# A change to a kernel

A Trainium2 kernel in raw Bass. Each change is traced through the code before it is run; then its result is given, and at the end why.

## The inputs

From the reference program:

~~~python
D_MODEL = 1024
BATCH = 1
SEQ = 512
DEPTH = 2
DEC_BATCH = 8
DEC_SEQ = 1
PAST_LEN = 2048
PAGE_SIZE = 128
N_A_LAYERS = DEPTH // 2
N_B_LAYERS = DEPTH - N_A_LAYERS
GROUP_CH = 16
N_GROUPS = D_MODEL // GROUP_CH
STATE_P = 64
DT_MIN = 0.001
DT_MAX = 0.1
N_HEADS = 16
HEAD_NOPE = 64
HEAD_ROPE = 32
HEAD_V = 64
KV_RANK = 256
Q_RANK = 384
ROPE_BASE = 10000.0
Q_BLOCK = 128
D_FF = 2816
FFN_RES = 0.5
EPS = 1e-6
NEG_BIG = -1e30
kernel_name = "yoco_s5_mla_macaron_step"
~~~

The reference program's inputs, by name, type and shape:

~~~text
x_prompt: float32 [1, 512, 1024]
x_sample: float32 [8, 1, 1024]
state_s5_re: float32 [1, 8, 64, 64]
state_s5_im: float32 [1, 8, 64, 64]
cache_ckv: float32 [160, 128, 256]
cache_kpe: float32 [160, 128, 32]
page_table: int32 [8, 16]
ffn_norm: float32 [2, 2, 1024]
ffn_w_gate: float32 [2, 2, 1024, 2816]
ffn_w_up: float32 [2, 2, 1024, 2816]
ffn_w_down: float32 [2, 2, 2816, 1024]
mix_norm: float32 [2, 1024]
s5_a_re: float32 [1, 64, 64]
s5_a_im: float32 [1, 64, 64]
s5_log_dt: float32 [1, 64]
s5_b_re: float32 [1, 64, 64, 16]
s5_b_im: float32 [1, 64, 64, 16]
s5_c_re: float32 [1, 64, 16, 64]
s5_c_im: float32 [1, 64, 16, 64]
s5_d: float32 [1, 1024]
s5_w_glu_v: float32 [1, 1024, 1024]
s5_w_glu_g: float32 [1, 1024, 1024]
mla_w_dq: float32 [1, 1024, 384]
mla_q_norm: float32 [1, 384]
mla_w_uq: float32 [1, 384, 16, 96]
mla_qn_norm: float32 [1, 64]
mla_qr_norm: float32 [1, 32]
mla_w_o: float32 [1, 1024, 1024]
kv_in_norm: float32 [1024]
kv_w_dkv: float32 [1024, 288]
kv_c_norm: float32 [256]
kv_kpe_norm: float32 [32]
kv_w_uk: float32 [256, 16, 64]
kv_w_uv: float32 [256, 16, 64]
~~~

## The kernel

This version passes the check below. Parts that the changes do not touch are left out, as marked.

~~~python
import math
from contextlib import ExitStack
import numpy as np
import concourse.bass as bass
from concourse import mybir
F32 = mybir.dt.float32
F32R = mybir.dt.float32r
I32 = mybir.dt.int32
BF16 = mybir.dt.bfloat16
ALU = mybir.AluOpType
ACT = mybir.ActivationFunctionType
AX = mybir.AxisListType
P = 128
D = 1024
KD = D // P
SEQ = 512
NB = 8
# ... lines 18 to 31 left out
QP = 4
# ... lines 33 to 36 left out
DQ = DN + DR
# ... lines 38 to 70 left out
GROUPS = ((0, 1, 2, 3), (4, 5, 6, 7), (8, 9, 10))
# ... lines 72 to 172 left out
        self.before = [max((m for m in range(n) if self.buf[m] == self.buf[n]), default=None) for n in range(self.n)]
# ... lines 174 to 195 left out
def yoco_step(nc, inp, out):
# ... lines 197 to 202 left out
    with ctx:
# ... lines 204 to 225 left out
        with ExitStack() as s:
            yo, yso = take(s, ("yo", [P, 4, D], F32), ("yso", [NB, D], F32))
# ... lines 228 to 276 left out
        ps = ctx.enter_context(nc.psum_tensor("ps", [P, 8, 512], F32))
# ... lines 278 to 303 left out
        bnat = tmpc[:, 0].rearrange("p r (n c) -> p r n c", c=GC)
        lam, lam_l, fac = prm(8, 2), prm(2, 2), prm(10, 2)
        lam_r, lam_i, fac_r, fac_i = (prm(8 + i) for i in range(4))
        hfirst = (h0[:, 0:HF, :], h0[:, HF:2 * HF, :])
        def wb(k):
            return wb2[:, :, :] if k % 3 == 2 else wba[:, k % 3]
        def plane(j):
            return bp[:, :, j, :, :].rearrange("p t r s -> p r t s")
        uv = cb[2][:, :, :].rearrange("p g r -> p (g r)")[:, 0:RT * NH * DV].rearrange("p (t m) -> p t m", t=RT)
        pb = ta[:, 0, 0:KB]
        pbT = ta[:, 1, 0:NQ * P].rearrange("p (m q) -> p m q", m=NQ)
        kbT = tb[:, 0, 0:4 * P].rearrange("p (g k) -> p g k", g=4)
        of = sq[:, 0, 0:NH // 2 * NB].rearrange("p (i b) -> p i b", b=NB)
        olat = sq[:, 1, 0:RT * NB * NH].rearrange("p (r b h) -> p r b h", r=RT, b=NB)
        ident = cst[:, C_ID:C_ID + P]
        cosT, sinT = cst[:, C_COS:C_COS + TOK], cst[:, C_SIN:C_SIN + TOK]
        w_in = [sem("w_in0"), sem("w_in1")]
        w_hi, w_lo, w_used = sem("w_hi"), sem("w_lo"), sem("w_used")
        x_in = [sem(f"x_in{j}") for j in range(5)]
        c_in, g_in, p_in, g_zero, filled = sem("c_in"), sem("g_in"), sem("p_in"), sem("g_zero"), sem("filled")
        id_in, gf_in, x_free = sem("ident_in"), sem("ffn_gain_in"), sem("x_free")
        g_tr, g_rdy, x_tr, x_upd, sq_rdy, ss_done = (sem(n) for n in ("g_tr", "g_rdy", "x_tr", "x_upd", "sq_rdy", "ss_done"))
        std_rdy, rstd_rdy, rb_rdy = sem("std_rdy"), sem("rstd_rdy"), sem("rb_rdy")
        xn_rdy, xh_rdy, xl_rdy = sem("xn_rdy"), sem("xh_rdy"), sem("xl_rdy")
        f_sig, f_g, f_u, f_t, f_h, f_hi, f_lo, g_sig = (sem(n) for n in ("f_sig", "f_g", "f_u", "f_t", "f_h", "f_hi", "f_lo", "g_sig"))
        m_zero, d_o2, t_in = sem("mla_zero"), sem("dec_o_head"), sem("trig_in")
        dch, ach, gch = sem("dch"), sem("ach"), sem("gch")
        pa, pd = sem("par_act"), sem("par_dve")
        s_in, s_s0, s_tr, s_u, s_z, s_w, s_e, s_ls, s_bb, s_bp, s_ctc, s_sb = (sem("s5_" + n) for n in (
            "in", "state_in", "tr", "u", "param_sb", "prepared", "param_ps", "lam_cols", "bb", "bp", "c_powers", "copied"))
        s_wb, s_x, s_xe, s_sc, s_sn, s_tp, s_ct, s_yp, s_ysp, s_y1, s_y2 = (sem("s5_" + n) for n in (
            "wb", "x", "x_sb", "scan", "sample", "taps_used", "ct", "y_ps", "ys_ps", "y", "y_sq"))
        s_kd, s_y3, s_y4, s_q5, s_q6, s_q7, s_fp, s_fe, s_fo = (sem("s5_" + n) for n in (
            "taps_d", "y_arg", "y_sig", "ys_out", "ys_hi", "ys_lo", "fin_ps", "fin", "fin_out"))
        k_ev, k_n, k_rot, k_rdy, k_ch, k_cl, k_op, k_oe, k_out = (sem("kv_" + n) for n in (
            "copied", "norm", "rot", "rdy", "hi", "lo", "out_ps", "out_sb", "out"))
        q_c, q_p, q_ev, q_ss, q_sd, q_rs, q_rb, q_ro, q_rot, q_rdy = (sem("q_" + n) for n in (
            "down", "tile", "copied", "ss", "std", "roots", "rb", "roped", "rot", "rdy"))
        l_in, l_tr, l_ev, l_q, l_qe, l_pe, l_s, l_rdy = (sem("lat_" + n) for n in (
            "in", "tr", "ev", "q", "q_sb", "qpe", "snew", "rdy"))
        a_k, a_ke, a_v, a_ve, a_mk, a_s, a_m, a_e, a_p, a_t, a_te, a_to, a_o, a_oh, a_ol, a_kp = (sem("att_" + n) for n in (
            "k", "k_sb", "v", "v_sb", "mask", "s", "max", "exp", "p", "tr", "tr_a", "tr_d", "o", "oh", "ol", "kpe"))
        a_qs = [sem("att_qs0"), sem("att_qs1")]
        d_in, d_kin = [sem(f"dec_in{j}") for j in range(3)], [sem(f"pool_in{j}") for j in range(3)]
        d_uv, d_pt, d_t, d_ta, d_td, d_s, d_m, d_e, d_pt2, d_pe, d_o, d_oe, d_rt, d_w, d_we, d_ws, d_wp, d_l, d_fin, d_of, d_oh, d_ol = (
            sem("dec_" + n) for n in ("uv", "pt", "tr", "tr_a", "tr_d", "s", "max", "exp", "p_tr", "p_sb", "o", "o_sb", "rows",
                                      "logw", "w", "w_norm", "w_ps", "lat_ps", "fin", "of", "oh", "ol"))
# ... lines 351 to 356 stand in the diff
        z_seed, z_p5, z_u2, z_sg, z_h = s_ctc, s_sb, s_wb, s_x, s_sc
        now = {"hi": 8, "lo": 2, "used": 4, "up": 1, "xh": 8, "xl": 1, "xf": 10, "ev": 1, "ps": 1, "ph": 1, "hh": 1, "hl": 8, "sum": 11,
               "add": 8, "seed": 8, "p5": 3, "u2": 16, "sg": 16, "h": 8, "in": (IN_0, IN_0)}
        ZB = {}
        for f_, sv_ in SEV.items():
            ZB[f_] = dict(now)
            for what, n_ in sv_.counts().items():
                now[what] = (now[what][0] + n_[0], now[what][1] + n_[1]) if what == "in" else now[what] + n_
        UPD = {"load": 0, "half": 8, "ffn00": 16, "glu": 24, "ffn01": 32, "ffn10": 40, "wo": 48, "ffn11": 56}
        SQ = {"load": 0, "ffn00": 8, "glu": 16, "ffn01": 24, "c": 32, "kp": 34, "ffn10": 35, "dq": 43, "wo": 46}
        HID = {"ffn00": 0, "ffn01": NF, "ffn10": 2 * NF, "ffn11": 3 * NF}
        NORM = {"ffn00": 1, "s5": 2, "ffn01": 3, "kv": 4, "ckv": 5, "mla": 6, "ffn11": 7}
        GEN = {"ffn00": 0, "glu": 8, "ffn01": 16, "kv": 24, "ffn10": 32, "mla": 40, "ffn11": XQ + QT}
        GAIN = {"ffn00": G_FFN[0][0], "s5": G_MIX[0], "ffn01": G_FFN[0][1], "kv": G_KV, "ffn10": G_FFN[1][0],
                "mla": G_MIX[1], "ffn11": G_FFN[1][1]}
        NEXT = {"ffn01": "kv", "ffn10": "mla"}
        XN = {"glu": 0}
        XF = {"glu": 0, "kv": KD - 1, "wo": 2 * (KD - 1)}
        LAYER = {"ffn00": (0, 0), "ffn01": (0, 1), "ffn10": (1, 0), "ffn11": (1, 1)}
        KV = at["kv"]
        DQ0, UQ0, PR0, WO0 = at["dq"], at["uq"], at["quad"], at["wo"]
        def halves(ap):
            return ap.rearrange("p (h t) -> p h t", h=2)
        def banks(b, rows=P):
            return ps[0:rows, b:b + 2, 0:HALF]
        def pieces(cuts, size=QTR):
            got = []
            for t in range(-(-TOK // size)):
                a, e = t * size, min(t * size + size, TOK)
                for n, (lo, hi) in enumerate(cuts):
                    if max(a, lo) < min(e, hi):
                        got.append((t, max(a, lo), min(e, hi), n, max(a, lo) - lo))
            return got
        HALVES, SPLIT = pieces([(0, HALF), (HALF, TOK)]), pieces([(0, SEQ), (SEQ, TOK)])
        def raw_of(name, n):
            sv = SEV[name]
            buf = rw[:, sv.load[n] % 2, :]
            if sv.kind[n][0] == "down":
                _, c, d = sv.kind[n]
                k = 2 * len(GROUPS[c])
                return buf[:, 0:k * 4 * P].rearrange("p (k m) -> p k m", k=k)[:, :, d % 4 * P:d % 4 * P + P]
            pair = buf.rearrange("p (a k m) -> p a k m", a=2, k=KD)
            if sv.kind[n][0] == "plain":
                _, f, mat = sv.kind[n]
                return pair[:, mat, :, f % 2 * P:f % 2 * P + P]
            _, p, j = sv.kind[n]
            if j in (1, 2, 5):
# ... lines 404 to 424 left out
        LAST = len(GROUPS) - 1
        def hid(name, c):
            if c == LAST and name in NEXT:
# ... lines 428 to 430 left out
        T0, T1_ = slice(0, HALF), slice(HALF, TOK)
        C_A, C_E, C_B = 4, 6, 0
        def down_bank(name, c, d):
            return 2 if d % 2 == 0 else 0 if name == "ffn11" and c == LAST else C_E
        DEC = slice(HP * (NQ - 1), P)
# ... lines 436 to 549 left out
        def _(sp):
# ... lines 551 to 590 left out
            def load_seven(name, i):
# ... lines 592 to 598 left out
                if kind[0] == "pair":
                    cols = slice(2 * kind[1] * P, 2 * (kind[1] + 1) * P)
                    for mat, w in enumerate(("ffn_w_gate", "ffn_w_up")):
                        sp.dma_start(rw[:, i % 2, 2 * D * mat:2 * D * (mat + 1)].rearrange("p (k m) -> p k m", k=KD),
                                     inp[w][l, h].rearrange("(k p) f -> p k f", p=P)[:, :, cols]).then_inc(z_in[i % 2], 16)
# ... lines 604 to 622 left out
            for t in range(KD):
                if t >= 2:
                    sp.wait_ge(s_tp, t - 1)
                for g in range(P // GC if t < 2 else P // GC // 2):
                    rows = slice(GC * g, GC * g + GC)
# ... lines 628 to 650 left out
            for j in range(2, NH // 4):
                load(UQ0 + j, (UQ0 + j) % 2, uq[:, :, j * 4 * DQ:(j + 1) * 4 * DQ], QT, 4 * DQ)
            ukd = inp["kv_w_uk"].rearrange("(t p) h d -> p t (h d)", p=P)
            uvd = inp["kv_w_uv"].rearrange("(t p) h d -> p t (h d)", p=P)
            def load_quad(q):
                n, par = PR0 + q, (PR0 + q) % 2
                sp.wait_ge(w_lo, n - 1)
                for o, src in ((0, ukd), (2 * RT, uvd)):
                    sp.dma_start(raw[par][:, o * P:(o + 2 * RT) * P].rearrange("p (t m) -> p t m", t=RT),
                                 src[:, :, 2 * q * P:2 * (q + 1) * P]).then_inc(w_in[par], 16)
            wo = inp["mla_w_o"][0].rearrange("(k p) f -> p k f", p=P)
            load_quad(0)
            load_quad(1)
            def nope_rows(i):
                for h in range(2):
                    sp.dma_start(qs[0:DN, 2 * (i % 2) + h, :], qq[DN * h:DN * h + DN, i, 0:SEQ]).then_inc(a_qs[i % 2], 16)
            def rope_rows(i):
                sp.wait_ge(q_rdy, i // 2 + 1)
                for h in range(2):
                    r0 = DN * h + DR * (i % 2)
                    sp.dma_start(qs[DN:DQ, 2 * (i % 2) + h, :], qq[r0:r0 + DR, NH // 2 + i // 2, 0:SEQ]).then_inc(a_qs[i % 2], 16)
            number, caches = page_loader(sp, d_in, range(SP_PG), range(SP_PG - 1))
            sp.wait_ge(q_ev, NQT)
            nope_rows(0)
            sp.wait_ge(q_ss, NQT)
            for j in range(4):
                sp.dma_start(kk[DN:DQ, j, :], kpT[DN:DQ, 0:SEQ]).then_inc(a_kp, 16)
            nope_rows(1)
            rope_rows(0)
            rope_rows(1)
            for i in range(2, NH // 2):
                if i % 2 == 0 and i // 2 + 1 < NH // 4:
                    load_quad(i // 2 + 1)
                elif i % 2 == 0:
                    load(WO0, WO0 % 2, wo[:, :, 0:P], KD)
                sp.wait_ge(a_s, (i - 1) * NSS)
                nope_rows(i)
                rope_rows(i)
                if i - 2 < AHEAD:
                    number(i - 2)
            load(WO0 + 1, (WO0 + 1) % 2, wo[:, :, P:2 * P], KD)
            caches()
            sp.wait_ge(d_o, NB - 2)
            sp.dma_start(uv[:, :, :], uvd).then_inc(d_uv, 16)
            for d in range(2, KD - 2):
                load(WO0 + d, (WO0 + d) % 2, wo[:, :, d * P:d * P + P], KD)
            sp.wait_ge(d_ol, 1)
            load_seven("ffn11", 0)
# ... lines 699 to 711 stand in the diff
        def _(act):
            own = Chain(act, ach)
            run = nc.scalar.activation
            act.dma_start(cst[:, 0:P], inp["consts"][:, 0:P]).then_inc(id_in, 16)
            act.dma_start(cst[:, P:C_COS], inp["consts"][:, P:C_COS]).then_inc(c_in, 16)
            act.dma_start(cst[:, C_ST:C_COLS], inp["consts"][:, C_ST:C_COLS]).then_inc(c_in, 16)
            act.dma_start(cst[0:NG, C_COS:C_COS + D], inp["consts"][0:NG, C_GRP:C_ALL]).then_inc(c_in, 16)
            for r, nm_ in enumerate(("re", "im")):
                act.dma_start(prm(r), inp[f"s5_a_{nm_}"][0]).then_inc(p_in, 16)
            act.dma_start(prm(2)[:, 0:1], inp["s5_log_dt"][0].rearrange("(g a) -> g a", a=1)).then_inc(p_in, 16)
            act.dma_start(pt[:, :], inp["page_table"].rearrange("b (g a) -> a (b g)", a=1)).then_inc(d_pt, 16)
            def hi(n, par_, width=None):
                if isinstance(n, int) and n >= total:
                    return
                size = slots.nk[n] * P if width is None else width
                act.wait_ge(w_in[par_], slots.arrived(n))
                if n >= 2:
                    act.wait_ge(w_used, n - 1)
                run(wh[par_][:, 0:size], raw[par_][:, 0:size], ACT.Copy).then_inc(w_hi, 1)
            def his(n, width=None):
                hi(n, n % 2, width)
            def his_q(n):
                act.wait_ge(w_in[n % 2], slots.arrived(n))
                act.wait_ge(w_used, n - 1)
                for part in query_cols(n % 2):
                    last = run(part(wh), part(raw, True), ACT.Copy)
                last.then_inc(w_hi, 1)
            def hi_loop(n0, i, step, size):
                par_ = n0 % 2
                act.wait_ge(w_in[par_], i * (8 * step) + slots.arrived(n0))
                act.wait_ge(w_used, i * step + (n0 - 1))
                run(wh[par_][:, 0:size], raw[par_][:, 0:size], ACT.Copy).then_inc(w_hi, 1)
            def square(tick, par_, src, upd):
                act.wait_ge(upd[0], upd[1])
                if not (isinstance(tick, int) and tick < 2):
                    act.wait_ge(ss_done, tick - 1)
                run(sq[0:src.shape[0], par_, 0:TOK], src, ACT.Square).then_inc(sq_rdy, 1)
            def std(tick, width, n):
                act.wait_ge(ss_done, tick)
                run(sd[:, 0:QTR], ps[:, 4, 0:QTR], ACT.Sqrt, bias=epsc[:, 0:1], scale=1.0 / width).then_inc(std_rdy, 1)
            def high(name, k):
                g = GAIN[name]
                run(xh[:, k, :], x[:, k, :], ACT.Copy, scale=gain[:, g + k:g + k + 1]).then_inc(xh_rdy, 1)
            def high_freed(name, stage):
                for k in range(KD - 1):
                    act.wait_ge(x_free, XF[stage] + k + 1)
                    high(name, k)
            act.wait_ge(filled, 2)
# ... lines 760 to 787 left out
            def seven(name):
# ... lines 789 to 799 left out
                for c, group in enumerate(GROUPS):
                    apart = c == LAST and name in NEXT
                    for p in group:
# ... lines 803 to 823 left out
                            continue
                        g, u = gbuf(p), ubufs(p)
                        seven_hi(name, n0 + 2)
                        if r == 0:
                            act.wait_ge(z_used, Z["used"] + sv.done[n0 - 1])
                            act.wait_ge(z_ph, Z["ph"] + 2)
                            hidden_hi(0, 0)
                            operand(O_B22, 4)
                            operand(O_T4, 5)
                        for mat in range(2):
                            act.wait_ge(z_used, Z["used"] + sv.done[n0] - 1 + mat)
                            if r == 0:
                                act.wait_ge(z_ev, Z["ev"] + 4 * PLAIN - 1)
                            else:
                                act.wait_ge(z_h, Z["h"] + 3 * r)
                            run(ps[:, C_B + mat, T0], ps[:, C_A + mat, T0], ACT.Copy).then_inc(z_seed, 1)
                        if apart and p == group[-1]:
                            hidden_hi(p - 2, c)
                        seven_hi(name, n0 + 3)
                        if r == 0:
                            act.wait_ge(z_ph, Z["ph"] + 4)
                            hidden_hi(1, 0)
                        elif p > group[0] and not apart:
                            hidden_hi(p - 1, c)
                        for mat in range(2):
                            act.wait_ge(z_used, Z["used"] + sv.done[n0 + 1] - 1 + mat)
                            if mat == 0:
                                act.wait_ge(z_hl, Z["hl"] + 2 * (p - 1))
                            run(u[:, 1, :] if mat else g[:, 1, T1_], ps[:, C_E + mat, T0], ACT.Copy).then_inc(z_p5, 1)
                        seven_hi(name, n0 + 4)
                        if apart and p == group[-1]:
                            hidden_hi(p - 1, c)
                        for mat in range(2):
                            act.wait_ge(z_used, Z["used"] + sv.done[n0 + 2] - 1 + mat)
                            run(u[:, 0, :] if mat else g[:, 0, T1_], ps[:, C_B + mat, T0], ACT.Copy).then_inc(z_u2, 1)
                        seven_hi(name, n0 + 5)
                        act.wait_ge(z_used, Z["used"] + sv.done[n0 + 3] - 1)
                        run(g[:, 0, T0], ps[:, C_A, T0], ACT.Silu).then_inc(z_sg, 1)
                        seven_hi(name, n0 + 6)
                        seven_hi(name, n0 + 7)
                        seven_hi(name, n0 + 8)
                        act.wait_ge(z_add, Z["add"] + 4 * r + 3)
                        run(g[:, :, T1_], g[:, :, T1_], ACT.Silu).then_inc(z_sg, 1)
                        act.wait_ge(z_used, Z["used"] + sv.done[n0 + 6] - 1)
                        run(g[:, 1, T0], ps[:, C_B, T0], ACT.Silu, scale=-1.0).then_inc(z_sg, 1)
                    act.wait_ge(z_h, Z["h"] + 3 * (rounds(group[-1]) + 1))
                    hidden_hi(group[-1], c)
# ... lines 871 to 876 stand in the diff
                                his(AFTER[name])
                            act.wait_ge(x_upd, UPD[name] + d + 1)
                            high(NEXT[name], d)
                            square(SQ[name] + d, (SQ[name] + d) % 2, x[:, d, :], (x_upd, UPD[name] + d + 1))
                if name == "ffn10":
                    act.wait_ge(z_lo, Z["lo"] + sv.start[group[-1]] + 6)
# ... lines 883 to 888 stand in the diff
                run(sd[:, QTR:2 * QTR], ps[:, 5, 0:QTR], ACT.Sqrt, bias=epsc[:, 0:1], scale=1.0 / DR).then_inc(std_rdy, 1)
            def kv_out():
                act.wait_ge(k_op, 1)
                run(cko[:, :, 0:R], ps[:, 6:8, :].rearrange("p b (t r) -> p (b t) r", t=2), ACT.Copy)
                run(cko[:, :, R:R + DR], ps[:, 4, 0:4 * DR].rearrange("p (t r) -> p t r", t=4), ACT.Copy)
                run(cks[:, :], ps[0:NB, 5, 0:R + DR], ACT.Copy).then_inc(k_oe, 1)
            def ffn_first():
                std(SQ["load"] + KD, D, 5)
                his(2)
                act.wait_ge(pd, 1)
                run(prm(5), prm(3), ACT.Exp)
                run(prm(18), prm(10), ACT.Sin)
                run(prm(19), prm(17), ACT.Sin).then_inc(pa, 1)
                for half in range(2):
                    for f in range(HF * half, HF * half + HF):
                        n = 2 * f + KD * half
                        if n > 0:
                            his(n + 2)
                        act.wait_ge(f_g, f + 1)
                        run(tb[:, f % 2, :], ta[:, f % 2, :], ACT.Sigmoid).then_inc(f_sig, 1)
                        his(n + 3)
                        act.wait_ge(f_h, f + 1)
                        run(h0[:, f - HF * half, :], ta[:, f % 2, :], ACT.Copy).then_inc(f_hi, 1)
                        if f == 3:
                            param_rows()
                    for d in range(KD):
                        n = 2 * HF * (half + 1) + KD * half + d
                        if half == 0 or d < KD - 1:
                            his(n + 2)
                        if half == 0 and d == 3:
                            c_columns()
                        if half == 1:
                            square(SQ["ffn00"] + d, (SQ["ffn00"] + d) % 2, x[:, d, :], (x_upd, UPD["ffn00"] + d + 1))
                std(SQ["ffn00"] + KD, D, 5)
            def param_rows():
                act.wait_ge(s_e, 1)
                for dst, b_ in ((lamc[:, :, :, :], 4), (plane(6), 6)):
                    last = run(dst, ps[:, b_:b_ + 2, :].rearrange("p b (t r s) -> p r (b t) s", r=2, s=NS), ACT.Copy)
                last.then_inc(s_z, 1)
            def c_columns():
                act.wait_ge(s_e, 3)
                act.wait_ge(s_w, W_LAM)
                for h in range(2):
                    for r in range(2):
                        src = ps[0:NS, 4 + 2 * r:6 + 2 * r, :].rearrange("p b (n h c) -> p (b n) h c", h=2, c=GC)
                        last = run(c0[NS * h:NS * h + NS, r, :, :], src[:, :, h, :], ACT.Copy, scale=-1.0 if r else 1.0)
                last.then_inc(s_z, 1)
# ... lines 936 to 973 left out
            def out_matrices(t):
                act.wait_ge(s_ct, CT_0 if t == 2 else CT[t - 1])
                act.wait_ge(s_yp, t - 1)
                for h in range(2):
                    rows = slice(NS * h, NS * h + NS)
# ... lines 979 to 989 left out
            def sigmoid(t):
                act.wait_ge(s_y3, t + 2)
# ... lines 992 to 1001 left out
            act.wait_ge(s_y3, 1)
# ... lines 1003 to 1223 left out
        def _(dve):
            own = Chain(dve, dch)
            V = nc.vector
            tt, stt, ts, copy = V.tensor_tensor, V.scalar_tensor_tensor, V.tensor_scalar, V.tensor_copy
# ... lines 1228 to 1248 left out
            def rms(n, dst=rstd, cols=QTR):
                dve.wait_ge(std_rdy, n)
                V.reciprocal(dst[:, 0:cols], sd[:, 0:cols]).then_inc(rstd_rdy, 1)
            def rms_row(name, meanwhile=None):
# ... lines 1253 to 1256 left out
                own(copy(halves(rbc[:, :]), banks(6)))
# ... lines 1258 to 1262 left out
            own(copy(x[:, :, SEQ:TOK], ps[:, 5, 0:KD * NB].rearrange("p (k b) -> p k b", b=NB)))
            for k in range(KD):
                dve.wait_ge(x_tr, k + 2)
                copy(x[:, k, 0:SEQ], ps[:, (2, 3, 6, 7)[k % 4], :]).then_inc(x_upd, 1)
                if k == 1:
                    dve.wait_ge(g_tr, 1)
                    copy(gain[:, 0:32], ps[:, 0, 0:32]).then_inc(g_rdy, 1)
# ... lines 1270 to 1298 left out
            own(copy(gain[:, 32:G_ROWS], ps[:, 5, 32:G_ROWS]))
# ... lines 1300 to 1305 left out
            def seven(name):
# ... lines 1307 to 1373 left out
                for c, group in enumerate(GROUPS):
                    apart = c == LAST and name in NEXT
                    for p in group:
# ... lines 1377 to 1422 left out
                        if apart and p == group[-1]:
# ... lines 1424 to 1433 left out
                        dve.wait_ge(z_sg, Z["sg"] + 3 * r + 1)
                        dve.wait_ge(z_used, Z["used"] + sv.done[n0 + 3])
                        tt(g[:, 0, T0], ps[:, C_A + 1, T0], g[:, 0, T0], ALU.mult).then_inc(z_h, 1)
                        ahead(n0 + 4)
                        seven_lo(name, n0 + 6)
                        behind = r == 0 or p > group[0] and (not apart or p == group[-1])
                        for mat in range(2):
                            fifth = u[:, 1, :] if mat else g[:, 1, T1_]
                            dve.wait_ge(z_used, Z["used"] + sv.done[n0 + 4] - 1 + mat)
                            dve.wait_ge(z_p5, Z["p5"] + 2 * r + 1 + mat)
                            stt(fifth, ps[:, C_B + mat, T0], -1.0, fifth, ALU.mult, ALU.subtract).then_inc(z_add, 1)
                        seven_lo(name, n0 + 7)
                        if behind:
                            hidden_lo(p - 1, c, 0)
                        for mat in range(2):
                            second = u[:, 0, :] if mat else g[:, 0, T1_]
                            dve.wait_ge(z_used, Z["used"] + sv.done[n0 + 5] - 1 + mat)
                            dve.wait_ge(z_u2, Z["u2"] + 2 * r + 1 + mat)
                            tt(second, second, ps[:, C_E + mat, T0], ALU.add).then_inc(z_add, 1)
                        seven_lo(name, n0 + 8)
                        if behind:
                            hidden_lo(p - 1, c, 1)
                    left_over(group[-1])
                    for half in range(2):
                        hidden_lo(group[-1], c, half)
                    for d in range(KD):
                        n, bank = sv.down[c] + d, down_bank(name, c, d)
                        seven_lo(name, n + 2)
                        ahead(n)
                        if apart and d >= 2:
                            if d >= 3:
                                dve.wait_ge(ss_done, SQ[name] + d - 2)
                            add_squares(SQ[name] + d - 1)
                        xd = halves(x[:, d, :])
                        dve.wait_ge(z_used, Z["used"] + sv.done[n])
                        done = stt(xd, banks(bank), 0.5, xd, ALU.mult, ALU.add)
                        if c < LAST:
                            done.then_inc(z_up, 1)
                            continue
                        done.then_inc(x_upd, 1)
                        if apart and d == KD - 2:
                            los(AFTER[name])
                        if apart:
                            dve.wait_ge(x_upd, UPD[name] + d + 1)
                            low(NEXT[name], d, GEN[NEXT[name]] + d)
                        elif d >= 1:
                            seven_result(d - 1)
                if not apart:
# ... lines 1482 to 1489 stand in the diff
                    stt(halves(cT[:, k, :]), halves(ckf[:, k, :]), gain[:, G_C + k:G_C + k + 1], banks(6), ALU.mult, ALU.mult)
                stt(halves(kw[:, 0, :]), halves(kpf[:, :]), gain[:, G_KPE:G_KPE + 1], banks(4), ALU.mult, ALU.mult).then_inc(k_n, 1)
            def kv_rope():
                dve.wait_ge(k_n, 1)
                dve.wait_ge(t_in, 16)
                tt(kw[:, 1, :], kw[:, 0, :], cosT, ALU.mult)
                dve.wait_ge(k_rot, 1)
                own(tt(halves(kw[:, 2, :]), halves(sinT), banks(4), ALU.mult))
                tt(kpT[:, :], kw[:, 1, :], kw[:, 2, :], ALU.add).then_inc(k_rdy, 1)
            def ffn_first():
                rms_row("ffn00", lambda: los(2))
                for half in range(2):
                    for f in range(HF * half, HF * half + HF):
                        n, j = 2 * f + KD * half, f % 2
                        dve.wait_ge(w_used, n + 1)
                        tt(halves(ta[:, j, :]), banks(0), halves(rbc[:, :]), ALU.mult).then_inc(f_g, 1)
                        if n > 0:
                            los(n + 2)
                        dve.wait_ge(w_used, n + 2)
                        tt(halves(sq[:, j, :]), banks(2), halves(rbc[:, :]), ALU.mult).then_inc(f_u, 1)
                        dve.wait_ge(f_sig, f + 1)
                        tt(ta[:, j, :], ta[:, j, :], tb[:, j, :], ALU.mult).then_inc(f_t, 1)
                        dve.wait_ge(f_t, f + 1)
                        tt(ta[:, j, :], ta[:, j, :], sq[:, j, :], ALU.mult).then_inc(f_h, 1)
                        los(n + 3)
                        dve.wait_ge(f_hi, f + 1)
                        tt(h0[:, HF + f - HF * half, :], ta[:, j, :], h0[:, f - HF * half, :], ALU.subtract).then_inc(f_lo, 1)
                        if 1 <= f - HF < L:
                            input_power(f - HF)
                    for d in range(KD):
                        n = 2 * HF * (half + 1) + KD * half + d
                        if half == 0 and d == 0:
                            lambda_columns()
                            input_matrix()
                        xd = halves(x[:, d, :])
                        dve.wait_ge(w_used, n + 1)
                        stt(xd, banks(2 * (d % 2)), 0.5, xd, ALU.mult, ALU.add).then_inc(x_upd, 1)
                        if half == 0 or d < KD - 1:
                            los(n + 2)
                        if half == 1 and d < L - 1:
                            output_power(d + 1, tmpc[:, 0], tmpc[:, 1])
            def lambda_columns():
                dve.wait_ge(s_e, 2)
                for w in range(3):
                    for h in range(2):
                        for c, r, sign in ((0, 0, 1.0), (1, 1, 1.0), (2, 1, -1.0), (3, 0, 1.0)):
                            first = (2 * w + r) * NG + h
                            if w < 2 or c < 2:
# ... lines 1538 to 1601 left out
            def argument(t):
                dve.wait_ge(s_y2, t + 2)
                stt(tb[:, t % 2, 0:SEQ], tb[:, t % 2, 0:SEQ], 1.0, ps[:, Y_BANK[t], :], ALU.add, ALU.mult).then_inc(s_y3, 1)
# ... lines 1605 to 1610 left out
            def first_tiles(step):
# ... lines 1612 to 1615 left out
                elif step == 1:
                    dve.wait_ge(s_y2, 1)
                    stt(ysb, ysb, 1.0, ysa, ALU.add, ALU.mult).then_inc(s_y3, 1)
# ... lines 1619 to 1725 left out
            def values(q, part):
# ... lines 1727 to 1733 left out
                copy(vv[:, q % 2, 2 * part:2 * part + 2, :], ps[:, bank, :].rearrange("p (t m) -> p t m", t=2)).then_inc(a_ve, 1)
# ... lines 1735 to 1745 left out
            for k in range(4):
                for h in range(4):
                    last = copy(qpe[DR * k:DR * k + DR, :, k, Q_POS[h]:NH:4], qq[DR * h:DR * h + DR, NH // 2:NQT, SEQ:TOK].rearrange("p g b -> p b g"))
# ... lines 1749 to 1769 left out
            def probs(i, f):
# ... lines 1771 to 1776 left out
                copy(pT[:, h, c:c + w], ps[:, 4 + f % 2, 0:w]).then_inc(a_to, 1)
# ... lines 1778 to 1786 left out
            def turned(b, q):
# ... lines 1788 to 1790 left out
                copy(cbT[:, q // 4, (q % 4) * 512:(q % 4) * 512 + 512], ps[:, (0, 1, 7)[(b * 9 + q) % 3], :]).then_inc(d_td, 1)
# ... lines 1792 to 1823 left out
            for b in range(NB):
# ... lines 1825 to 1835 left out
                copy(pbT[:, :, :], ps[:, 4, :].rearrange("p (m q) -> p m q", m=NQ)).then_inc(d_pe, 1)
# ... lines 1837 to 1845 left out
            copy(mrow[:, :, :], ps[0:NB, 7, 0:P].rearrange("p (q h) -> p q h", q=NQ))
            own(copy(lrow[:, :, :], ps[0:NB, 7, P:2 * P].rearrange("p (q h) -> p q h", q=NQ)))
# ... lines 1848 to 1862 left out
            own(copy(nwt[:, :, :], ps[:, 7, NB * HP:2 * NB * HP].rearrange("p (b h) -> p b h", b=NB)))
# ... lines 1864 to 1874 left out
            for h in range(2):
                last = copy(of[DV * h:DV * h + DV, :, :],
# ... lines 1877 to 1901 left out
        def _(pe):
# ... lines 1903 to 1955 left out
                input_turns(k)
                if k == 1:
                    pe.wait_ge(gf_in, 16)
                    turn(ps[:, 0, 0:32], grow[0:32, :], 32).then_inc(g_tr, 1)
            pe.wait_ge(filled, 2)
            def dense(name, n, bank, k, src, first, last):
                h_, l_ = src
                cols = slice(k * P, k * P + P)
                for m, (w, srcs) in enumerate(((slot_h(name, n), (h_, l_)), (slot_l(name, n), (h_,)))):
                    for half in range(2):
                        for s, src_ in enumerate(srcs):
                            got = mm(ps[:, bank + half, T0], w[:, cols], src_[:, k, half * HALF:half * HALF + HALF],
                                     start=first and m == 0 and s == 0, stop=last and m == 1)
                return got
            def seven(name):
                sv, Z, U, S = SEV[name], ZB[name], UPD[name], SQ.get(name)
                last = {"ffn01": SQ["glu"], "ffn11": SQ["wo"]}.get(name)
                def plain(f, mat, ready=None, each=None):
                    n = 2 * f + mat
                    pe.wait_ge(z_lo, Z["lo"] + n + 1)
                    for k in range(KD):
                        if ready is not None:
                            pe.wait_ge(ready[0], ready[1] + k + 1)
                        got = dense(name, n, 2 * mat, k, (xh, xl), k == 0, k == KD - 1)
                        if each is not None and k < KD - 1:
                            each(k)
                    got.then_inc(z_used, 1)
                def seventh(p, j, mat, bank, first):
                    n = sv.start[p] + j
                    for k in range(4):
                        cols = slice((4 * mat + k) * P, (4 * mat + k + 1) * P)
                        for m, (w, srcs) in enumerate(((slot_h(name, n), (xoh, xol)), (slot_l(name, n), (xoh,)))):
                            for s, src in enumerate(srcs):
                                got = mm(ps[:, bank + mat, T0], w[:, cols], src[:, j, k, :],
                                         start=first and k == 0 and m == 0 and s == 0, stop=k == 3 and m == 1, skip_group_check=True)
                    got.then_inc(z_used, 1)
                def down(c, d):
                    n, bank = sv.down[c] + d, down_bank(name, c, d)
                    k_n = 2 * len(GROUPS[c])
                    pe.wait_ge(z_lo, Z["lo"] + n + 1)
                    for k in range(k_n):
                        if d == 0:
                            pe.wait_ge(z_hl, Z["hl"] + 2 * GROUPS[c][0] + k + 1)
                        got = dense(name, n, bank, k, hid(name, c), k == 0, k == k_n - 1)
                        if k == 2 and c == LAST and name == "ffn11" and d >= 1:
                            result(d - 1)
                    got.then_inc(z_used, 1)
                def result(d):
# ... lines 2004 to 2009 stand in the diff
                def first_tiles():
                    if name == "ffn10":
                        pe.wait_ge(k_ev, 1)
                        plain(0, 0, (xl_rdy, GEN[name]))
                        kv_sums()
                        pe.wait_ge(k_ev, 2)
                        plain(0, 1)
                        kv_spread()
                        pe.wait_ge(z_ev, Z["ev"] + 1)
                        plain(1, 0)
                        kv_rotate()
                        pe.wait_ge(z_ev, Z["ev"] + 2)
                        plain(1, 1)
                        kv_turn()
                    else:
                        pe.wait_ge(x_upd, {"ffn01": UPD["glu"], "ffn11": UPD["wo"]}[name] + KD - 1)
                        plain(0, 0, (xl_rdy, GEN[name]))
                        sums(last + KD - 1, (last + KD - 1) % 2, False)
                        plain(0, 1, each=spread_at(name))
                        pe.wait_ge(z_ev, Z["ev"] + 1)
                        plain(1, 0)
                        pe.wait_ge(z_ev, Z["ev"] + 2)
                        plain(1, 1)
                    for f in range(2, 2 * PLAIN):
                        pe.wait_ge(z_ev, Z["ev"] + 2 * f - 1)
                        plain(f, 0)
                        pe.wait_ge(z_ev, Z["ev"] + 2 * f)
                        plain(f, 1)
                first_tiles()
                for c, group in enumerate(GROUPS):
                    for p in group:
                        if p < PLAIN:
                            continue
                        n0, r = sv.start[p], rounds(p)
                        for j, (bank, first) in enumerate(((C_A, True), (C_E, True), (C_B, False), (C_A, False), (C_B, False), (C_E, False), (C_B, False))):
                            pe.wait_ge(z_lo, Z["lo"] + n0 + j + 1)
                            if r == 0:
                                pe.wait_ge(z_xl, Z["xl"] + j + 1)
                                if j == 0 and name == "ffn10":
                                    pe.wait_ge(k_oe, 1)
                            for mat in range(2):
                                if j == 0 and r > 0:
                                    pe.wait_ge(z_h if mat else z_sg, Z["h" if mat else "sg"] + 3 * r - 2)
                                elif j == 1 and r > 0:
                                    pe.wait_ge(z_add, Z["add"] + 4 * r - 1 + mat)
                                    if p == group[0]:
                                        pe.wait_ge(z_up, Z["up"] + KD * c)
# ... lines 2057 to 2065 left out
                    for d in range(KD):
# ... lines 2067 to 2072 left out
                        elif d >= 2 and c < LAST:
# ... lines 2074 to 2080 left out
                else:
                    result(KD - 1)
# ... lines 2083 to 2202 left out
            def tap_products(t):
# ... lines 2204 to 2208 left out
                for r in range(2):
                    for q in range(QP):
                        cols, n = slice(32 * q, 32 * q + 32), QP * t + q
                        mm(ps[cols, t // 4, c:c + GC], be[r][:, t, cols], c0[:, r, n, :],
                           start=r == 0, stop=r == 1, skip_group_check=True)
                for r in range(2):
                    for q in range(QP):
                        cols, n = slice(32 * q, 32 * q + 32), QP * t + q
                        got = mm(ps[cols, t // 4, c + GC:c + L * GC], be[r][:, t, cols],
# ... lines 2218 to 2226 left out
            for t in range(KD):
# ... lines 2228 to 2235 left out
                for r in range(2):
                    k = 2 * t + r
                    pe.wait_ge(s_wb, k + 1)
                    for i in range(L):
                        for q in range(QP):
                            rows = slice(32 * q, 32 * q + 32)
                            mm(ps[:, QP * (t % 2) + q, r * XW:r * XW + NCH], wb(k)[rows, L - 1 - i, :], u[rows, t, i * NCH:(i + 1) * NCH],
                               start=i == 0, stop=i == L - 1, skip_group_check=True)
                    for q in range(QP):
                        rows = slice(32 * q, 32 * q + 32)
# ... lines 2246 to 2260 left out
            def from_states(t):
                pe.wait_ge(s_ct, CT[t])
                pe.wait_ge(s_sc, t + 1)
                for i in range(L):
                    for r in range(2):
                        for q in range(QP):
                            cols = slice(32 * q, 32 * q + 32)
                            got = mm(ps[cols, Y_BANK[t], i * NCH:i * NCH + NCH].rearrange("p (b m) -> p b m", m=NBK), ct[:, t % 2, i, r, cols],
                                     xs[:, r, QP * t + q, :, 0:NB8].rearrange("p m b -> p b m"), start=False, stop=i == L - 1 and r == 1, skip_group_check=True)
                got.then_inc(s_yp, 1)
            def sample():
# ... lines 2272 to 2274 left out
                for t in range(KD):
                    for r in range(2):
                        for q in range(QP):
                            cols = slice(32 * q, 32 * q + 32)
                            got = mm(ps[cols, 7, NB * t:NB * t + NB], ct0[:, r, t, cols], sn[:, r, QP * t + q, :],
# ... lines 2280 to 2336 left out
            def query(i):
# ... lines 2338 to 2343 left out
                for k in range(QT):
                    if i == 0:
                        pe.wait_ge(xl_rdy, XQ + k + 1)
                    for o, (w, srcs) in enumerate(((wh, (cqh, cql)), (wl, (cqh,)))):
                        cols = w[n % 2][:, k * 4 * DQ + m * P:k * 4 * DQ + m * P + P]
                        for half in range(2):
                            for s, src in enumerate(srcs):
                                got = mm(ps[:, 2 * (i % 2) + half, 0:HALF], cols, src[:, k, half * HALF:half * HALF + HALF],
# ... lines 2352 to 2407 left out
            def values(q, part):
# ... lines 2409 to 2411 left out
                for t in range(2):
                    rows = slice((2 * part + t) * P, (2 * part + t + 1) * P)
# ... lines 2414 to 2652 left out
        def _(pool):
# ... lines 2654 to 2707 left out
            for r in range(2):
                for h in range(2):
                    rows = slice(NS * h, NS * h + NS)
# ... lines 2711 to 2750 left out
            def out_matrices(t):
                if t >= 2:
                    pool.wait_ge(s_yp, t - 1)
                for h in range(2):
                    rows = slice(NS * h, NS * h + NS)
# ... lines 2756 to 2769 left out
            for h in range(2):
                rows = slice(NS * h, NS * h + NS)
# ... lines 2772 to 2785 left out
            def tap_blocks(t):
                pool.wait_ge(s_tp, t - 1)
                for g in range(P // GC // 2, P // GC):
                    rows = slice(GC * g, GC * g + GC)
# ... lines 2790 to 2826 left out
~~~

## The check

Each version is built for the chip and then run in the instruction-level simulator with its race detector on. The run must end, and the outputs must be finite and agree with the reference within bounds. A version can fail by a data race, a semaphore race, a deadlock, NaN or inf, wrong values, a read of memory that it has not written, or a refusal by the build. The simulator fills memory that was never written with NaN and refuses most reads of bytes that still belong to an earlier tile. The race detector takes semaphore waits and drains, with what follows from them, as order. Queue order serves between TensorE's matmuls and transposes, except in the row-tile case below; on another engine it does not order a compute instruction's write after an earlier compute instruction's read, whatever the distance. It also counts as data races, when nothing orders them, two engines on one PSUM bank and 32-partition quadrant, reads included; two matmuls from different row tiles of one tiling mode into one bank and quadrant; and two Pool instructions in which different Q7 cores both read or both write the same 16 partitions, the cores being counted from each operand's start partition. A wait on an engine's compute instruction covers its earlier compute instructions. Most reads of SBUF or PSUM bytes last written under another tensor's name are refused, padding included.

## Change 1, to the kernel above

~~~diff
--- before.py
+++ after.py
@@ -351,6 +351,7 @@
         s_kp, KP_ALL = d_kin[0:2], 3 * 16 * (P // GC // 2)
         s_kb = [sem("s5_taps_blocks0"), sem("s5_taps_blocks1")]
         y_tr, y_sb, y_out = sem("y_tr"), sem("y_sb"), sem("y_out")
+        y_sa, YA_0 = s_y3, 9
         z_in, IN_0 = x_in[0:2], 16
         z_hi, z_lo, z_used, z_up, z_xh, z_xl, z_xf = s_u, s_z, s_w, s_y1, s_yp, s_ysp, s_ct
         z_ev, z_ps, z_ph, z_hh, z_hl, z_sum, z_add = s_ls, s_bb, s_bp, s_sn, s_tp, s_e, s_xe
@@ -699,13 +700,17 @@
             for d in range(KD - 2, KD):
                 load(WO0 + d, (WO0 + d) % 2, wo[:, :, d * P:d * P + P], KD)
             loads_seven("ffn11", 1)
-            sp.wait_ge(y_sb, KD // 2)
-            sp.dma_start(out[0][0].rearrange("(t p) d -> p t d", p=P)[:, :, 0:512], yo[:, :, 0:512]).then_inc(y_out, 16)
-            sp.dma_start(out[1][:, 0, 0:512], yso[:, 0:512]).then_inc(y_out, 16)
-            sp.wait_ge(y_sb, KD)
-            sp.dma_start(out[0][0].rearrange("(t p) d -> p t d", p=P)[:, :, 512:1024], yo[:, :, 512:1024]).then_inc(y_out, 16)
-            sp.dma_start(out[1][:, 0, 512:1024], yso[:, 512:1024]).then_inc(y_out, 16)
-            sp.wait_ge(y_out, 64)
+            for d0, d1 in ((0, 4), (4, 6), (6, 7), (7, 8)):
+                sp.wait_ge(y_sb, d1)
+                sp.wait_ge(y_sa, YA_0 + d1)
+                cols = slice(d0 * P, d1 * P)
+                sp.dma_start(out[0][0].rearrange("(t p) d -> p t d", p=P)[:, :, cols], yo[:, :, cols]).then_inc(y_out, 16)
+                if d1 in (4, 7):
+                    cols = slice(0 if d1 == 4 else 4 * P, d1 * P)
+                    sp.dma_start(out[1][:, 0, cols], yso[:, cols]).then_inc(y_out, 16)
+                elif d1 == KD:
+                    sp.dma_start(out[1][:, 0, cols], yso[:, cols]).then_inc(y_out, 16)
+            sp.wait_ge(y_out, 16 * 7)
             sp.wait_ge(k_out, 64)
             sp.wait_ge(s_fo, 96)
         @block.scalar
@@ -871,6 +876,8 @@
                     for d in range(KD):
                         n = sv.down[c] + d
                         seven_hi(name, n + 2)
+                        if c == LAST and not apart and d >= 1:
+                            result(d - 1)
                         if apart:
                             if d == KD - 2:
                                 act.wait_ge(z_used, Z["used"] + sv.done[n])
@@ -883,6 +890,12 @@
                     act.dma_start(cst[:, C_COS:C_ST], inp["consts"][:, C_COS:C_ST]).then_inc(t_in, 16)
                 if name in NEXT:
                     act.wait_ge(z_used, Z["used"] + sv.done[-1])
+                else:
+                    result(KD - 1)
+            def result(d):
+                act.wait_ge(y_tr, d + 1)
+                run(yo[:, 2:4, d * P:d * P + P], ps[:, 4 + 2 * (d % 2), 2 * P:4 * P].rearrange("p (t m) -> p t m", t=2), ACT.Copy)
+                run(yso[:, d * P:d * P + P], ps[0:NB, 5 + 2 * (d % 2), 0:P], ACT.Copy).then_inc(y_sa, 1)
             def kv_std():
                 act.wait_ge(ss_done, SQ["kp"] + 1)
                 run(sd[:, 0:QTR], ps[:, 4, 0:QTR], ACT.Sqrt, bias=epsc[:, 0:1], scale=1.0 / R)
@@ -1482,8 +1495,7 @@
                     seven_result(KD - 1)
             def seven_result(d):
                 dve.wait_ge(y_tr, d + 1)
-                copy(yo[:, :, d * P:d * P + P], ps[:, 4 + 2 * (d % 2), :].rearrange("p (t m) -> p t m", t=4))
-                copy(yso[:, d * P:d * P + P], ps[0:NB, 5 + 2 * (d % 2), 0:P]).then_inc(y_sb, 1)
+                copy(yo[:, 0:2, d * P:d * P + P], ps[:, 4 + 2 * (d % 2), 0:2 * P].rearrange("p (t m) -> p t m", t=2)).then_inc(y_sb, 1)
             def kv_norm():
                 dve.wait_ge(rb_rdy, NORM["ckv"])
                 for k in range(RT):
@@ -2004,6 +2016,7 @@
                     pe.wait_ge(x_upd, U + d + 1)
                     if d >= 2:
                         pe.wait_ge(y_sb, d - 1)
+                        pe.wait_ge(y_sa, YA_0 + d - 1)
                     for t in range(4):
                         turn(ps[:, 4 + 2 * (d % 2), t * P:t * P + P], x[:, d, t * P:t * P + P])
                     turn(ps[0:NB, 5 + 2 * (d % 2), 0:P], x[:, d, SEQ:TOK]).then_inc(y_tr, 1)
~~~

### Trace

1. The diff, hunk by hunk.
- Names: `y_sa, YA_0 = s_y3, 9` reuses semaphore `s_y3` with a base of 9.
- Sync queue: the output goes out in four column groups (0 to 4, 4 to 6, 6 to 7, 7 to 8), each behind `y_sb` and `y_sa`; the final wait becomes `16 * 7`.
- ScalarE loop over `d`: `result(d - 1)` in the last group of an `ffn` outside `NEXT`.
- ScalarE `result`: reads PSUM bank `4 + 2 * (d % 2)` columns 256 to 511 and bank `5 + 2 * (d % 2)` rows 0 to 7; writes `yo[:, 2:4]` and `yso`; increments `y_sa`.
- VectorE `seven_result`: now reads only columns 0 to 255 of bank `4 + 2 * (d % 2)`; writes `yo[:, 0:2]`; increments `y_sb`.
- TensorE `result`: an added wait on `y_sa`.

2. Semaphore base. Does `s_y3` stand at 9 when the final block begins? The printed increments are `argument(t)` and `first_tiles` step 1. The waits are `s_y3 >= 1` on ScalarE and `s_y3 >= t + 2` in `sigmoid(t)`, so t = 7 waits for 9. Eight tiles and one sample term give 9, which agrees with `YA_0`. The new increments run from 10 to 17. The old waits are on ScalarE itself ahead of the new increments in its program, and none exceeds 9. The old increments come from VectorE before the s5 phase ends, long before the new ones. The calls of `argument` are left out, but the wait of 9 in the passing code shows that the count reaches at least 9.

3. Which passes take the new path? The condition is `c == LAST and not apart`. `NEXT` holds `ffn01` and `ffn10`, so among the names given to `seven`, only `ffn11` lacks an entry. `result(d - 1)` runs for d = 1 to 7, and `else: result(KD - 1)` gives the eighth. Eight increments of `y_sa` match VectorE's eight of `y_sb`.

4. Output DMA. Trips: d1 = 4 waits `y_sb >= 4`, `y_sa >= 13` and sends `yo` columns 0 to 511 and `yso` 0 to 511. d1 = 6 waits 6 and 15, and sends `yo` 512 to 767 only. d1 = 7 waits 7 and 16, sends `yo` 768 to 895 and `yso` 512 to 895. d1 = 8 waits 8 and 17, sends the last 128 columns of both. The `yo` DMAs are 4 and the `yso` DMAs 3, so 7 in all and 112 for `y_out`, equal to the wait. Every column is covered once. `yso` is written only by ScalarE, and `y_sa` sits on its instruction, which covers the preceding `yo[:, 2:4]` activation as an earlier instruction of that engine.

5. Operands. ScalarE may read PSUM and write SBUF. Source `ps[:, bank, 256:512]` rearranged to [128, 2, 128] matches `yo[:, 2:4, 128 columns]`. The VectorE source [128, 2, 128] matches `yo[:, 0:2]`. `yso` takes [8, 128] from rows 0 to 7. All shapes agree.

6. Deadlock. TensorE `result(d)` for d >= 2 waits `y_sb >= d - 1` and `y_sa >= 9 + d - 1`. For d = 2 that needs ScalarE's `result(0)`, which is in its loop at d = 1, after `seven_hi(name, n + 2)`. TensorE calls `result(2)` inside `down(LAST, 3)` at `k == 2`. ScalarE at d = 1 needs only `y_tr >= 1`, posted inside `down(LAST, 1)`. For the last, `result(7)` on TensorE waits for `y_sa >= 15`, given by ScalarE `result(5)` at d = 6. `seven_hi` bodies are left out, but at d it prepares tile n + 2, two ahead of the tile TensorE works on, and `result(d - 1)` follows it and waits for a transpose in `down(d)`. Tile n was prepared before trip d - 1, so `down(d)` has its weights. No cycle shows.

7. Reuse of the transposed bank. The TensorE write of `result(d)` into banks 4 + 2 * (d % 2) and the next waits for both readers of `result(d - 2)`: `y_sb >= d - 1` and `y_sa >= YA_0 + d - 1` are the counts after index d - 2. The write after read closes there. `down_bank` for the last `ffn11` group gives 2 or 0, spanning banks 0 to 3, so the accumulations stay off banks 4 to 7.

8. The two readers of one bank. Take d = 0. TensorE writes bank 4 through four `turn` calls and bank 5 through a fifth, which increments `y_tr` to 1. ScalarE `act.wait_ge(y_tr, d + 1)` passes at 1 and reads `ps[:, 4, 256:512]` on all 128 partitions. VectorE `dve.wait_ge(y_tr, d + 1)` passes at the same count and reads `ps[:, 4, 0:256]` on all 128 partitions. The columns are disjoint, but the bank is 4 for both and all four quadrants are shared. Does anything order the two reads?

9. Candidates for that order. VectorE at d = 1 first waits `z_used >= ... sv.done[n]`, does the `stt`, then calls `seven_result(0)`. That wait is on TensorE finishing `down(LAST, 1)`, which depends on nothing from ScalarE's `result(0)`: TensorE looks at `y_sa` only from `result(2)`. `seven_lo(name, n + 2)` on VectorE can at most wait on the conversion of tile n + 2, which ScalarE issues before `result(0)`, not after. In the other direction ScalarE's `result(0)` has only the `y_tr` wait, and its preceding `seven_hi` comes ahead of VectorE's `seven_result(0)`. `y_sb` is waited on only by TensorE and the sync queue. So no chain runs from either read to the other.

10. A middle trip and the last. At index 3 both read bank 6 after `y_tr >= 4`, ScalarE in trip d = 4 and VectorE in trip d = 4 after its `stt`; same picture. At index 7, bank 6 again: VectorE `seven_result(KD - 1)` and ScalarE `result(KD - 1)` both follow `y_tr >= 8` with no further wait, so the reads start nearly together. The Trainium skill, in its PSUM page, states that ScalarE reading with VectorE reading on one bank and quadrant raises the collision, at disjoint columns too, and that most of such reads return wrong data. The check counts two engines on one bank and quadrant as a race, reads included.

11. Bank 5 or 7 is read by ScalarE alone now. SBUF writes to `yo[:, 0:2]` and `yo[:, 2:4]` are disjoint. The storage beneath `yo` is shared with left-out buffers; ScalarE reaches it behind `y_tr`, which follows TensorE's wait on VectorE's `x_upd`, though earlier users are not all printed.

12. Weighing: counts, shapes, DMA coverage and waits for reuse all hold. The unordered pair of reads in one bank occurs for all eight columns and does not depend on schedule for its lack of order. The forecast is a data race by PSUM bank conflict, first at bank 4 for d = 0.

Verdict before the run: it fails with a data race (chance of passing: 4 in 100).

### Result

The version failed with a data race.

~~~text
PsumBankConflict: PSUM bank conflict (core 0): DVE READ(ps) and the earlier Activation READ(ps) both use PSUM bank 4, partitions 0-31, and nothing orders them: the earlier instruction is Activation instruction #1227 and engine DVE is only synchronized with Activation instructions through #1226.
Prior Instruction I-4745 : ACT Activation wait:S[y_tr]>=1 out=[dt.float32@yo_set+2048:[[4096, 128], [1024, 2], [1, 128]]] in=[dt.float32@ps_set+2304:[[4096, 128], [1, 256]], 0, 1, 0] func=ActivationFunctionType.Copy 
Current Instruction I-8559 : DVE TensorCopy wait:S[y_tr]>=1 out=[dt.float32@yo_set:[[4096, 128], [1024, 2], [1, 128]]] in=[dt.float32@ps_set+2048:[[4096, 128], [1, 256]]]  update:S[y_sb]++1
~~~

## Trying a fix

Steps 8 and 9 found this: I-4745 is ScalarE's `yo[:, 2:4]` read, I-8559 VectorE's `yo[:, 0:2]` copy, both in bank 4 behind `y_tr` at 1. Each reader needs its own bank; moving the upper two transposes beside the sample rows keeps the reads parallel.

~~~diff
--- before.py
+++ after.py
@@ -895,6 +895,6 @@
             def result(d):
                 act.wait_ge(y_tr, d + 1)
-                run(yo[:, 2:4, d * P:d * P + P], ps[:, 4 + 2 * (d % 2), 2 * P:4 * P].rearrange("p (t m) -> p t m", t=2), ACT.Copy)
-                run(yso[:, d * P:d * P + P], ps[0:NB, 5 + 2 * (d % 2), 0:P], ACT.Copy).then_inc(y_sa, 1)
+                run(yo[:, 2:4, d * P:d * P + P], ps[:, 5 + 2 * (d % 2), 0:2 * P].rearrange("p (t m) -> p t m", t=2), ACT.Copy)
+                run(yso[:, d * P:d * P + P], ps[0:NB, 5 + 2 * (d % 2), 2 * P:3 * P], ACT.Copy).then_inc(y_sa, 1)
             def kv_std():
                 act.wait_ge(ss_done, SQ["kp"] + 1)
@@ -2019,6 +2019,6 @@
                         pe.wait_ge(y_sa, YA_0 + d - 1)
                     for t in range(4):
-                        turn(ps[:, 4 + 2 * (d % 2), t * P:t * P + P], x[:, d, t * P:t * P + P])
-                    turn(ps[0:NB, 5 + 2 * (d % 2), 0:P], x[:, d, SEQ:TOK]).then_inc(y_tr, 1)
+                        turn(ps[:, 4 + 2 * (d % 2) + t // 2, t % 2 * P:t % 2 * P + P], x[:, d, t * P:t * P + P])
+                    turn(ps[0:NB, 5 + 2 * (d % 2), 2 * P:3 * P], x[:, d, SEQ:TOK]).then_inc(y_tr, 1)
                 def first_tiles():
                     if name == "ffn10":
~~~

VectorE now reads only banks 4 and 6, ScalarE only 5 and 7, and TensorE still waits for both before reuse. Bank 5 or 7 holds 384 of 512 columns, and its transposes never accumulate. TensorE now writes all quadrants of banks 5 and 7, whose earlier full-height readers should be ordered through `x_upd`. What remains is the storage under `yo` and `yso`, now also written by ScalarE, and left-out uses of `s_y3`. A pass is likely. Chance of passing: 87 in 100.

The patched version passed the check.

The pass confirms that separate banks end the unordered pair, and that TensorE's writes to all quadrants of banks 5 and 7 bring no new fault in the simulator; the patched version was not run on a chip. The patch cures the fault and adds no wait. Both engines still share the evacuation, and the output groups stay. The forecast's doubts over the `yo` storage and `s_y3` rested on left-out lines. No other printed place needs mending.

## Why change 1 failed

Two engines may not use one PSUM bank and 32-partition quadrant unordered, reads and disjoint columns included; the check's text and the Trainium skill's PSUM page give this rule. In the first kernel VectorE alone read the transposed results out of PSUM. By the skill page a chip meets the fault too where the reads overlap: it raises `PSUM_COLLISION`, and colliding reads mostly return wrong data.

The trace in hindsight. The forecast of a data race, first at bank 4 for d = 0, was right. Steps 8 and 9 decided it and hold.

Step 2 rested on left-out calls of `argument`, step 6 on the left-out body of `seven_hi`, and step 11 on earlier users of the `yo` storage. The patched version keeps `y_sa`, `YA_0`, the regrouped DMAs and ScalarE's writes to both `yo[:, 2:4]` and `yso`, so the simulator's pass settles those doubts for it.

To carry over. When a change splits the evacuation of a PSUM tile between ScalarE and VectorE, check that each engine's reads lie in a different bank or different 32-partition quadrants, or that a semaphore orders them; disjoint columns within one bank and quadrant do not separate two reads.
